# A change to a kernel

A Trainium2 kernel in Tile for eight cores. Each change is traced through the code before it is run; then its result is given, and at the end why.

## The inputs

From the reference program:

~~~python
D_MODEL = 1024
BATCH = 1
SEQ = 1024
DEPTH = 2
N_MIXERS = 2
EXPAND = 2
D_INNER = EXPAND * D_MODEL
A_CHUNK = 128
A_GROUPS = 8
A_GROUP_DIM = D_INNER // A_GROUPS
B_HEADDIM = 64
B_HEADS = D_INNER // B_HEADDIM
B_GROUPS = 8
B_HEADS_PER_GROUP = B_HEADS // B_GROUPS
B_STATE = 128
B_CONV = 4
B_CHUNK = 128
B_GN = B_GROUPS * B_STATE
B_CONV_DIM = D_INNER + 2 * B_GN
B_IN_DIM = D_INNER + B_CONV_DIM + B_HEADS
N_A_LAYERS = (DEPTH + 1) // N_MIXERS
N_B_LAYERS = DEPTH // N_MIXERS
NORM_EPS = 1e-6
LN_EPS = 1e-5
kernel_name = "hybrid_sgu_ssd_interleaved"
_drawn_inputs = setup_float32
def setup_float32(seed: int = 0) -> dict:
    key = jax.random.key(0)
    ks = jax.random.split(key, 20)
    f32 = jnp.float32
    nA, nB = N_A_LAYERS, N_B_LAYERS
    x = jax.random.normal(ks[0], (BATCH, SEQ, D_MODEL), f32)
    norm_w = 1.0 + 0.02 * jax.random.normal(ks[1], (DEPTH, D_MODEL), f32)
    final_norm_w = 1.0 + 0.02 * jax.random.normal(ks[2], (D_MODEL,), f32)
    a_w_in = jax.random.normal(ks[3], (nA, D_MODEL, 3 * D_INNER), f32) * D_MODEL ** -0.5
    a_ln_w = 1.0 + 0.02 * jax.random.normal(ks[4], (nA, D_INNER), f32)
    a_ln_b = 0.02 * jax.random.normal(ks[5], (nA, D_INNER), f32)
    a_w_s = jax.random.normal(ks[6], (nA, A_GROUPS, A_CHUNK, A_CHUNK), f32) * A_CHUNK ** -0.5
    a_b_s = 1.0 + 0.1 * jax.random.normal(ks[7], (nA, A_GROUPS, A_CHUNK), f32)
    a_w_out = jax.random.normal(ks[8], (nA, D_INNER, D_MODEL), f32) * D_INNER ** -0.5
    b_w_in = jax.random.normal(ks[9], (nB, D_MODEL, B_IN_DIM), f32) * D_MODEL ** -0.5
    b_conv_w = jax.random.normal(ks[10], (nB, B_CONV, B_CONV_DIM), f32) * B_CONV ** -0.5
    b_conv_b = 0.02 * jax.random.normal(ks[11], (nB, B_CONV_DIM), f32)
    dt0 = jnp.exp(jax.random.uniform(ks[12], (nB, B_HEADS), f32, np.log(1e-3), np.log(1e-1)))
    b_dt_bias = dt0 + jnp.log(-jnp.expm1(-dt0))
    b_a_log = jnp.log(jax.random.uniform(ks[13], (nB, B_HEADS), f32, 1.0, 16.0))
    b_d_skip = 1.0 + 0.1 * jax.random.normal(ks[14], (nB, B_HEADS), f32)
    b_norm_w = 1.0 + 0.02 * jax.random.normal(ks[15], (nB, D_INNER), f32)
    b_w_out = jax.random.normal(ks[16], (nB, D_INNER, D_MODEL), f32) * D_INNER ** -0.5
    return {"x": x, "norm_w": norm_w, "final_norm_w": final_norm_w,
            "a_w_in": a_w_in, "a_ln_w": a_ln_w, "a_ln_b": a_ln_b, "a_w_s": a_w_s, "a_b_s": a_b_s,
            "a_w_out": a_w_out,
            "b_w_in": b_w_in, "b_conv_w": b_conv_w, "b_conv_b": b_conv_b, "b_dt_bias": b_dt_bias,
            "b_a_log": b_a_log, "b_d_skip": b_d_skip, "b_norm_w": b_norm_w, "b_w_out": b_w_out}
def setup_float32(seed=0):
    import zlib
    import numpy as np
    out = dict(_drawn_inputs(seed))
    spreads = {}
    factors = {'final_norm_w': 2.783,
     'a_ln_w': 7.191,
     'a_ln_b': 6.761,
     'b_conv_b': 3.19,
     'b_norm_w': 4.342}
    for name, (base, spread) in spreads.items():
        noise = np.random.default_rng([zlib.crc32(name.encode()), seed]).standard_normal(out[name].shape)
        drawn = base * np.exp(spread * noise) if base else spread * noise
        out[name] = __import__('jax').numpy.asarray(drawn.astype(out[name].dtype))
    for name, factor in factors.items():
        out[name] = (out[name] * factor).astype(out[name].dtype)
    return out
def setup_inputs():
    return {k: jnp.asarray(v).astype(jnp.bfloat16) for k, v in setup_float32(0).items()}
~~~

## The kernel

This version passes the check below.

~~~python
import concourse.bass as bass
from concourse import mybir
ALL = ("core_a", "core_b", "hbm")
BF = mybir.dt.bfloat16
F32 = mybir.dt.float32
AF = mybir.ActivationFunctionType
OP = mybir.AluOpType
ET = mybir.EngineType
AX = mybir.AxisListType
PIECES = [(0, 256), (256, 256), (512, 256), (768, 256)]
def input_shard_spec():
    return {
        "x": (None, ALL, None),
        "a_w_out": (None, None, ALL),
        "b_w_out": (None, None, ALL),
    }
def kernel(tc, ins, outs):
    nc = tc.nc
    out = outs[0]
    V, S, G, T = nc.vector, nc.scalar, nc.gpsimd, nc.tensor
    import contextlib
    with contextlib.ExitStack() as st:
        pool = st.enter_context(tc.sbuf_pool(name="sb", bufs=1))
        wk = st.enter_context(tc.sbuf_pool(name="wk", bufs=3))
        ps = st.enter_context(tc.psum_pool(name="ps", bufs=1))
        def sb(name, shape, dt=BF):
            return pool.tile(shape, dt, name=name)
        def pmm(w=512):
            t = ps.tile([128, 512], F32, name="mm", tag="mm", bufs=4)
            return t
        xt = sb("xt", [128, 1024])
        nc.sync.dma_start(out=xt[:, 0:512], in_=ins["x"][0][:, 0:512])
        nc.scalar.dma_start(out=xt[:, 512:1024], in_=ins["x"][0][:, 512:1024])
        nwr = sb("nwr", [8, 128])
        nc.scalar.dma_start(out=nwr[:], in_=ins["norm_w"][0].rearrange("(k p) -> k p", p=128))
        S.preload_act_table_set("natural_log_exp_and_others")
        pid = nc.sync.partition_id()
        Q = nc.sync
        wv = sb("wv", [128, 8, 256])
        wzu = sb("wzu", [128, 8, 512])
        wao = sb("wao", [128, 16, 128])
        wz = sb("wz", [128, 8, 260])
        wxb = sb("wxb", [128, 8, 512])
        fwb = sb("fwb", [128, 128])
        wbo = sb("wbo", [128, 16, 128])
        awin = ins["a_w_in"][0].rearrange("(k p) n -> p k n", p=128)
        bwin = ins["b_w_in"][0].rearrange("(k p) n -> p k n", p=128)
        Q.dma_start(out=wv[:], in_=awin[:, :, bass.ds(pid * 256 + 4096, 256)])
        stg = sb("stg", [32, 128])
        rows = {}
        nr = [0]
        def prow(name, ap, n, pat=None):
            rows[name] = nr[0]
            d = stg[nr[0]:nr[0] + n, :]
            Q.dma_start(out=d, in_=ap)
            nr[0] += n
        def two(ap):
            return ap.rearrange("(i p) -> i p", p=128)
        wsr = sb("wsr", [128, 128])
        Q.dma_start(out=wsr[:], in_=ins["a_w_s"][0, bass.ds(pid, 1)].rearrange("o t s -> (o t) s"))
        lnbb = sb("lnbb", [128, 256])
        Q.dma_start(out=lnbb[:], in_=ins["a_ln_b"][:, bass.ds(pid * 256, 256)].to_broadcast([128, 256]))
        bsr = sb("bsr", [1, 128])
        Q.dma_start(out=bsr[:], in_=ins["a_b_s"][0, bass.ds(pid, 1), :])
        prow("lnw", two(ins["a_ln_w"][0, bass.ds(pid * 256, 256)]), 2)
        prow("nw1", two(ins["norm_w"][1, bass.ds(pid * 128, 128)]), 1)
        for tap in range(4):
            prow(f"cwx{tap}", two(ins["b_conv_w"][0, tap, bass.ds(pid * 256, 256)]), 2)
        prow("cwB", ins["b_conv_w"][0, :, bass.ds(pid * 128 + 2048, 128)], 4)
        prow("cwC", ins["b_conv_w"][0, :, bass.ds(pid * 128 + 3072, 128)], 4)
        prow("cbx", two(ins["b_conv_b"][0, bass.ds(pid * 256, 256)]), 2)
        prow("cbB", two(ins["b_conv_b"][0, bass.ds(pid * 128 + 2048, 128)]), 1)
        prow("cbC", two(ins["b_conv_b"][0, bass.ds(pid * 128 + 3072, 128)]), 1)
        bnwb = sb("bnwb", [128, 256])
        NR = nr[0]
        Q.dma_start(out=wzu[:, :, 0:256], in_=awin[:, :, bass.ds(pid * 256, 256)])
        Q.dma_start(out=wzu[:, :, 256:512], in_=awin[:, :, bass.ds(pid * 256 + 2048, 256)])
        hv = sb("hv", [128, 3, 4])
        def loadsA():
            V.memset(wao[0:1, 0, 0:1], 0.0)
            V.memset(wz[0:1, 0, 0:1], 0.0)
            Q.dma_start(out=wao[:], in_=ins["a_w_out"][0].rearrange("(k p) n -> p k n", p=128))
            Q.dma_start(out=wz[:, :, 0:256], in_=bwin[:, :, bass.ds(pid * 256, 256)])
            Q.dma_start(out=wz[:, :, 256:260], in_=bwin[:, :, bass.ds(pid * 4 + 6144, 4)])
            for i, nme in enumerate(("b_dt_bias", "b_a_log", "b_d_skip")):
                Q.dma_start(out=hv[:, i, :], in_=ins[nme][:, bass.ds(pid * 4, 4)].to_broadcast([128, 4]))
        def loadsB(part):
            if part == 0:
                V.memset(wxb[0:1, 0, 256:512], 0.0)
                Q.dma_start(out=wxb[:, :, 256:384], in_=bwin[:, :, bass.ds(pid * 128 + 4096, 128)])
                Q.dma_start(out=wxb[:, :, 384:512], in_=bwin[:, :, bass.ds(pid * 128 + 5120, 128)])
            else:
                V.memset(wxb[0:1, 0, 0:256], 0.0)
                Q.dma_start(out=wxb[:, :, 0:256], in_=bwin[:, :, bass.ds(pid * 256 + 2048, 256)])
        def loadsC():
            V.memset(fwb[0:1, 0:1], 0.0)
            V.memset(wbo[0:1, 0, 0:1], 0.0)
            V.memset(bnwb[0:1, 0:1], 0.0)
            Q.dma_start(out=bnwb[:], in_=ins["b_norm_w"][:, bass.ds(pid * 256, 256)].to_broadcast([128, 256]))
            Q.dma_start(out=fwb[:], in_=ins["final_norm_w"][bass.ds(pid * 128, 128)].unsqueeze(0).to_broadcast([128, 128]))
            Q.dma_start(out=wbo[:], in_=ins["b_w_out"][0].rearrange("(k p) n -> p k n", p=128))
        ident = sb("ident", [128, 128])
        ones = sb("ones", [128, 128])
        um = sb("um", [128, 128])
        t1m = sb("t1m", [128, 128])
        mhalf = sb("mhalf", [128, 16], F32)
        V.memset(ones[:], 1.0)
        V.memset(mhalf[:], -0.5)
        eps6 = sb("eps6", [128, 1], F32)
        V.memset(eps6[:], 1e-6)
        G.affine_select(out=um[:], in_=ones[:], compare_op=OP.is_ge, fill=0.0, base=0, pattern=[[1, 128]], channel_multiplier=-1)
        G.affine_select(out=ident[:], in_=um[:], compare_op=OP.is_ge, fill=0.0, base=0, pattern=[[-1, 128]], channel_multiplier=1)
        G.affine_select(out=t1m[:], in_=ones[:], compare_op=OP.is_gt, fill=0.0, base=0, pattern=[[-1, 128]], channel_multiplier=1)
        def warm(n):
            wrm = pmm()
            for _ in range(n):
                T.matmul(wrm[:].rearrange("p (a b) -> p a b", a=4), ones[:], ones[:].unsqueeze(1).to_broadcast([128, 4, 128]), start=True, stop=True)
        warm(9)
        NP = len(PIECES)
        xnT = [sb(f"xnT{h}", [128, 8, 4, 128]) for h in range(2)]
        x2 = sb("x2", [128, 8, 128])
        stg_all = sb("stg_all", [128, 8, 8, 6], F32)
        gA = [sb(f"gA{p}", [128, 8, 2, n]) for p, (t0, n) in enumerate(PIECES)]
        hst = [sb(f"hst{p}", [128, 8, n // 128], F32) for p, (t0, n) in enumerate(PIECES)]
        late = [sb(f"late{p}", [128, 8 * (n // 128) * 130]) for p, (t0, n) in enumerate(PIECES)]
        hnP = [late[p][:, 0:8 * n].rearrange("p (r t) -> p r t", r=8) for p, (t0, n) in enumerate(PIECES)]
        gB = gA
        fin = [late[p][:].rearrange("p (r c d) -> p r c d", r=8, d=130) for p, (t0, n) in enumerate(PIECES)]
        shared = [x2, stg_all, *xnT, *gA, *hst, *late]
        with tc.collective(replica_groups=[list(range(8))], shared_outs=[t[:] for t in shared], sems=len(shared) + 4 * NP) as cc:
            semit = iter(cc.sems)
            def send(dst, src, pat, repeat=True):
                s = next(semit)
                kw = {"repeat": pat} if repeat else {"rearrange": pat}
                inc = cc.remote_dma_broadcast_einops(dst, src, remote_sem=s, **kw)
                cc.wait_inc(s, inc, acquire=[dst])
            def rsqrt(dst, src, n, scale, eps):
                t = wk.tile([128, 16], F32, name="rsq", tag="rsq", bufs=4)
                G.tensor_scalar(out=t[:, 0:n], in0=src, scalar1=scale, scalar2=eps, op0=OP.mult, op1=OP.add)
                G.tensor_tensor(out=dst, in0=t[:, 0:n], in1=mhalf[:, 0:n], op=OP.pow)
            with tc.manual_schedule(engines={ET.PE, ET.DVE, ET.Activation, ET.Pool}):
                program(locals())
def program(L):
    class N:
        pass
    o = N()
    o.__dict__.update(L)
    nc, tc, out, V, S, G, T, wk, ps, sb, pmm, send, rsqrt = (o.nc, o.tc, o.out, o.V, o.S, o.G, o.T, o.wk, o.ps, o.sb, o.pmm, o.send, o.rsqrt)
    xt, wv, wzu, wao, wz, wxb, wbo = o.xt, o.wv, o.wzu, o.wao, o.wz, o.wxb, o.wbo
    ident, ones, um, t1m = o.ident, o.ones, o.um, o.t1m
    xnT, x2, stg_all, gA, hst, hnP, gB, fin, rows = o.xnT, o.x2, o.stg_all, o.gA, o.hst, o.hnP, o.gB, o.fin, o.rows
    NP = len(PIECES)
    def bk(kind, shape, dt):
        w = 1024 if dt == BF else 512
        a = ps.tile([128, w], dt, name="bk" + kind, tag="bk" + kind, bufs=1)
        n = 1
        for d in shape[1:]:
            n *= d
        a = a[0:shape[0], 0:n]
        if len(shape) == 3:
            a = a.rearrange("p (a b) -> p a b", b=shape[2])
        return a
    eps6 = o.eps6
    sq = sb("sq", [128, 1024])
    ss = sb("ss", [128, 5], F32)
    S.activation(sq[:, 0:512], xt[:, 0:512], AF.Square, scale=1.0 / 32, accum_out=ss[:, 0:1])
    V.scalar_tensor_tensor(out=sq[:, 512:1024], in0=xt[:, 512:1024], scalar=1.0 / 1024, in1=xt[:, 512:1024], op0=OP.mult, op1=OP.mult, accum_out=ss[:, 1:2])
    S.activation(ss[:, 2:3], ss[:, 0:1], AF.Identity, bias=eps6[:])
    S.activation(ss[:, 3:4], ss[:, 1:2], AF.Ln, bias=ss[:, 2:3])
    S.activation(ss[:, 4:5], ss[:, 3:4], AF.Exp, scale=-0.5)
    xn = sb("xn", [128, 1024])
    xnl = [sb(f"xnl{h}", [128, 512]) for h in range(2)]
    for h in range(2):
        V.tensor_scalar(out=xn[:, h * 512:(h + 1) * 512], in0=xt[:, h * 512:(h + 1) * 512], scalar1=ss[:, 4:5], scalar2=None, op0=OP.mult)
    tpn = bk('st', [128, 8], BF)
    T.transpose(tpn, o.nwr[:], ident[0:8, 0:8])
    nw0 = sb("nw0", [128, 8])
    V.tensor_copy(nw0[:], tpn)
    for h in range(2):
        tp = bk(('sm', 'tr')[h], [128, 512], BF)
        for k in range(4):
            T.transpose(tp[:, k * 128:(k + 1) * 128], xn[:, (h * 4 + k) * 128:(h * 4 + k + 1) * 128], ident[:])
        for j in (0, 2):
            xq = xnl[h][:].rearrange("p (k t) -> p k t", k=4)[:, j:j + 2]
            V.tensor_tensor(out=xq, in0=tp.rearrange("p (k t) -> p k t", k=4)[:, j:j + 2], in1=nw0[:, h * 4 + j:h * 4 + j + 2].unsqueeze(2).to_broadcast([128, 2, 128]), op=OP.mult)
            send(xnT[h][:, :, j:j + 2, :], xq, "R p k t -> S p R k t")
    send(x2[:], xt[:].rearrange("p (s d) -> p s d", s=8), "R p S d -> S p R d", repeat=False)
    NR = o.NR
    tpw = bk('y', [128, 128], BF)
    T.transpose(tpw, o.wsr[:], ident[:])
    wsT = sb("wsT", [128, 128])
    V.tensor_tensor(out=wsT[:], in0=tpw, in1=um[:], op=OP.mult)
    Ct = sb("Ct", [128, 2, 128])
    for i in range(2):
        cps = bk(('sm', 'st')[i], [128, 128], F32)
        T.matmul(cps, o.lnbb[:, i * 128:(i + 1) * 128], wsT[:], start=True, stop=False)
        T.matmul(cps, ones[0:1, :], o.bsr[:], start=False, stop=True)
        S.copy(Ct[:, i, :], cps)
    vraw = sb("vraw", [128, 8, 256])
    vhat = sb("vhat", [128, 8, 256])
    st_l = sb("st_l", [128, 8, 6], F32)
    def vmm(p, b, ks):
        for c_ in range(2):
            for k in ks:
                T.matmul(p[:, c_ * 256:(c_ + 1) * 256], xnT[k // 4][:, b * 2 + c_, k % 4, :], wv[:, k, :], start=(k == 0 and c_ == 0), stop=(k == 7), skip_group_check=True)
    def vev(p, b):
        for c_ in range(2):
            V.bn_stats(st_l[:, b * 2 + c_, :], p[:, c_ * 256:(c_ + 1) * 256])
        S.copy(vraw[:, 2 * b:2 * b + 2, :], p[:].rearrange("p (c d) -> p c d", c=2))
    o.warm(2)
    pv_ = [pmm() for _ in range(4)]
    for ks in ((0, 1), (2, 3)):
        for b in range(4):
            vmm(pv_[b], b, ks)
    def pv(name, i=0):
        c = rows[name] + i
        return prm[:, c:c + 1]
    dg = sb("dg", [128, 4, 4, 128])
    def mkdg(ct):
        for tap in range(4):
            col = pv(f"cwx{tap}", ct) if ct < 2 else pv("cwB" if ct == 2 else "cwC", tap)
            V.tensor_scalar(out=dg[:, ct, tap, :], in0=ident[:], scalar1=col, scalar2=None, op0=OP.mult)
    prm = sb("prm", [128, NR], F32)
    for b in range(4):
        vmm(pv_[b], b, range(4, 8))
        vev(pv_[b], b)
        if b == 2:
            tps = bk('tr', [128, NR], BF)
            T.transpose(tps, o.stg[0:NR, :], ident[0:NR, 0:NR])
    send(stg_all[:], st_l[:], "R p c s -> S p R c s")
    S.preload_act_table(AF.Silu)
    o.loadsA()
    V.tensor_copy(prm[:], tps)
    mkdg(0)
    mkdg(1)
    mv = sb("mv", [128, 8, 2], F32)
    rv = sb("rv", [128, 8], F32)
    def lnf(p):
        for c in (2 * p, 2 * p + 1):
            V.bn_aggr(mv[:, c, :], stg_all[:, :, c, :])
        rsqrt(rv[:, 2 * p:2 * p + 2], mv[:, 2 * p:2 * p + 2, 1], 2, 1.0, 1e-5)
        for c in (2 * p, 2 * p + 1):
            V.tensor_scalar(out=vhat[:, c, :], in0=vraw[:, c, :], scalar1=mv[:, c, 0:1], scalar2=rv[:, c:c + 1], op0=OP.subtract, op1=OP.mult)
    zus = {}
    def zu(p):
        t0, n = PIECES[p]
        c0, ncn = t0 // 128, n // 128
        zs = wk.tile([128, 2, n], BF, name="zsA", tag="zsA", bufs=2)
        us = wk.tile([128, 2, n], BF, name="usA", tag="usA", bufs=2)
        zus[p] = us
        qs = []
        for ct in range(4):
            q = pmm()
            qs.append(q)
            for k in range(8):
                T.matmul(q[:, 0:n].rearrange("p (c t) -> p c t", t=128), wzu[:, k, ct * 128:(ct + 1) * 128], xnT[k // 4][:, c0:c0 + ncn, k % 4, :], start=(k == 0), stop=(k == 7))
            if ct < 2:
                S.activation(zs[:, ct, :], q[:, 0:n], AF.Silu)
            else:
                V.tensor_tensor(out=us[:, ct - 2, :], in0=q[:, 0:n], in1=zs[:, ct - 2, :], op=OP.mult)
    def mix(p):
        t0, n = PIECES[p]
        c0, ncn = t0 // 128, n // 128
        us = zus[p]
        gsrc = wk.tile([128, 2, n], BF, name="gsA", tag="gsA", bufs=3)
        for i in range(2):
            q = pmm()
            for c in range(ncn):
                T.matmul(q[:, c * 128:(c + 1) * 128], vhat[:, c0 + c, i * 128:(i + 1) * 128], wsT[:], start=True, stop=True)
            m = wk.tile([128, n], BF, name="mA", tag="mA", bufs=2)
            V.scalar_tensor_tensor(out=m[:].rearrange("p (c t) -> p c t", t=128), in0=q[:, 0:n].rearrange("p (c t) -> p c t", t=128), scalar=pv("lnw", i), in1=Ct[:, i, :].unsqueeze(1).to_broadcast([128, ncn, 128]), op0=OP.mult, op1=OP.add)
            V.tensor_tensor(out=gsrc[:, i, :], in0=m[:], in1=us[:, i, :], op=OP.mult)
        send(gA[p][:], gsrc[:], "R p i t -> S p R i t")
    hb = sb("hb", [128, 1024])
    hsqs, hrs, Rbs = {}, {}, {}
    def aout(p):
        t0, n = PIECES[p]
        c0, ncn = t0 // 128, n // 128
        q = pmm()
        for c in range(ncn):
            T.matmul(q[:, c * 128:(c + 1) * 128], x2[:, c0 + c, :], ident[:], start=(c == 0), stop=False, skip_group_check=True)
        for k in range(16):
            T.matmul(q[:, 0:n], wao[:, k, :], gA[p][:, k // 2, k % 2, :], start=False, stop=(k == 15), skip_group_check=True)
        hw = wk.tile([128, n], BF, name="hw", tag="hw", bufs=2)
        V.tensor_scalar(out=hw[:], in0=q[:, 0:n], scalar1=pv("nw1"), scalar2=None, op0=OP.mult)
        hsq = wk.tile([128, n], BF, name="hsq", tag="hsq", bufs=2)
        S.activation(hsq[:], q[:, 0:n], AF.Square)
        S.copy(hb[:, t0:t0 + n], q[:, 0:n])
        hsqs[p] = hsq
        send(hnP[p], hw[:], "R p t -> S p R t")
    def hsum(p):
        t0, n = PIECES[p]
        ncn = n // 128
        sp = bk('sm', [128, 4], F32)
        for c in range(ncn):
            T.matmul(sp[:, c:c + 1], hsqs[p][:, c * 128:(c + 1) * 128], ones[:, 0:1], start=True, stop=True)
        hl = wk.tile([128, 4], F32, name="hl", tag="hl", bufs=2)
        V.tensor_copy(hl[:, 0:ncn], sp[:, 0:ncn])
        send(hst[p][:], hl[:, 0:ncn], "R p c -> S p R c")
    def hrstd(p):
        t0, n = PIECES[p]
        ncn = n // 128
        hss = wk.tile([128, 4], F32, name="hss", tag="hss", bufs=2)
        V.tensor_reduce(out=hss[:, 0:ncn], in_=hst[p][:].rearrange("p r c -> p c r"), axis=AX.X, op=OP.add)
        hr = wk.tile([128, 4], F32, name="hr", tag="hr", bufs=4)
        rsqrt(hr[:, 0:ncn], hss[:, 0:ncn], ncn, 1.0 / 1024, 1e-6)
        hrs[p] = [hr, None]
    def hdg(p):
        t0, n = PIECES[p]
        hr = hrs[p][0]
        dgr = wk.tile([128, n], BF, name="dgr", tag="dgr", bufs=2)
        for c in range(n // 128):
            V.tensor_scalar(out=dgr[:, c * 128:(c + 1) * 128], in0=ident[:], scalar1=hr[:, c:c + 1], scalar2=None, op0=OP.mult)
        hrs[p][1] = dgr
    def hR(p):
        t0, n = PIECES[p]
        rp = pmm()
        T.matmul(rp[:, 0:n], ones[:], hrs[p][1][:], start=True, stop=True)
        Rb = wk.tile([128, n], F32, name="Rb", tag="Rb", bufs=2)
        S.copy(Rb[:], rp[:, 0:n])
        Rbs[p] = Rb
    def bconst():
        hvf = sb("hvf", [128, 3, 4], F32)
        V.tensor_copy(hvf[:], o.hv[:])
        dsk = sb("dsk", [128, 2], F32)
        for i in range(2):
            G.tensor_copy(dsk[0:64, i:i + 1], hvf[0:64, 2, 2 * i:2 * i + 1])
            G.tensor_copy(dsk[64:128, i:i + 1], hvf[64:128, 2, 2 * i + 1:2 * i + 2])
        dgD = sb("dgD", [128, 2, 128])
        for i in range(2):
            G.tensor_scalar(out=dgD[:, i, :], in0=ident[:], scalar1=dsk[:, i:i + 1], scalar2=None, op0=OP.mult)
        o.hvf, o.dgD = hvf, dgD
    lnf(0)
    zu(0)
    mix(0)
    o.loadsB(0)
    lnf(1)
    zu(1)
    mix(1)
    o.loadsB(1)
    mkdg(2)
    lnf(2)
    bconst()
    zu(2)
    mix(2)
    lnf(3)
    mkdg(3)
    aout(0)
    zu(3)
    hsum(0)
    mix(3)
    aout(1)
    hrstd(0)
    hdg(0)
    aout(2)
    hsum(1)
    hR(0)
    hvf, dgD = o.hvf, o.dgD
    pre = sb("pre", [128, 4, 1028])
    V.memset(pre[:, :, 0:3], 0.0)
    prev = sb("prev", [128, 256], F32)
    prevb = sb("prevb", [128, 256])
    prevb7 = sb("prevb7", [128, 256])
    one1 = sb("one1", [128, 1], F32)
    V.memset(one1[:], 1.0)
    nA = sb("nA", [128, 4], F32)
    st = [dict() for _ in range(NP)]
    chs = [dict() for _ in range(8)]
    def zdt(p, c):
        D = st[p]
        if c == 0:
            D["z"] = wk.tile([128, 2, 256], BF, name="zB", tag="zB", bufs=2)
            D["zr"] = wk.tile([128, 2, 256], BF, name="zr", tag="zr", bufs=2)
            D["dtr"] = wk.tile([128, 2, 4], F32, name="dtr", tag="dtr", bufs=2)
        q = pmm()
        for k in range(8):
            T.matmul(q[:, 0:260], hnP[p][:, k, c * 128:(c + 1) * 128], wz[:, k, :], start=(k == 0), stop=(k == 7))
        rc = hrs[p][0][:, c:c + 1]
        V.scalar_tensor_tensor(out=D["dtr"][:, c, :], in0=q[:, 256:260], scalar=rc, in1=hvf[:, 0, :], op0=OP.mult, op1=OP.add)
        S.activation(D["zr"][:, c, :], q[:, 0:256], AF.Copy, scale=rc)
    def dts(p):
        D = st[p]
        m4 = 8
        def w4(name, k=1, dt=F32):
            return wk.tile([128, m4 * k], dt, name=name, tag=name, bufs=2)
        dflat = D["dtr"][:].rearrange("p c j -> p (c j)")
        if p == 0:
            S.activation(nA[:], hvf[:, 1, :], AF.Exp)
            V.tensor_scalar(out=nA[:], in0=nA[:], scalar1=-1.0, scalar2=None, op0=OP.mult)
        na = w4("na")
        V.scalar_tensor_tensor(out=na[:], in0=dflat, scalar=-1.0, in1=dflat, op0=OP.mult, op1=OP.min)
        e1 = w4("e1")
        S.activation(e1[:], na[:], AF.Exp)
        l1 = w4("l1")
        S.activation(l1[:], e1[:], AF.Ln, bias=1.0)
        D["dtp"] = dtp = w4("dtp", 2)
        V.scalar_tensor_tensor(out=dtp[:, 0:m4], in0=dflat, scalar=0.0, in1=l1[:], op0=OP.max, op1=OP.add)
        dA = w4("dA")
        V.tensor_tensor(out=dA[:].rearrange("p (c j) -> p c j", j=4), in0=dtp[:, 0:m4].rearrange("p (c j) -> p c j", j=4), in1=nA[:].unsqueeze(1).to_broadcast([128, 2, 4]), op=OP.mult)
        D["dAh"] = dAh = w4("dAh", 1, BF)
        D["dAl"] = dAl = w4("dAl", 1, BF)
        V.tensor_copy(dAh[:], dA[:])
        V.tensor_tensor(out=dAl[:], in0=dA[:], in1=dAh[:], op=OP.subtract)
        D["sr"] = []
        for c in range(2):
            sr = wk.tile([128, 4, 128], BF, name="sr", tag="sr", bufs=4)
            G.tensor_tensor(out=sr[:], in0=um[:].unsqueeze(1).to_broadcast([128, 4, 128]), in1=dAh[:, c * 4:c * 4 + 4].unsqueeze(2).to_broadcast([128, 4, 128]), op=OP.mult)
            D["sr"].append(sr)
    def dcs(p):
        D = st[p]
        cs = bk("sm", [128, 3, 8], F32)
        for h, dAx in enumerate((D["dAh"], D["dAl"])):
            for i, Lm in enumerate((um, t1m, ones)):
                T.matmul(cs[:, i, :], Lm[:], dAx[:], start=(h == 0 and i == 0), stop=(h == 1), skip_group_check=True)
        ec = wk.tile([128, 3, 8], F32, name="ec", tag="ec", bufs=2)
        S.activation(ec[:], cs, AF.Exp)
        D["ec"] = ec
    def dtp2(p):
        D = st[p]
        V.tensor_tensor(out=D["dtp"][:, 8:16], in0=D["dtp"][:, 0:8], in1=D["ec"][:, 1, :], op=OP.mult)
    def dseg(p, c):
        D = st[p]
        if c == 0:
            D["dec"] = wk.tile([128, 2, 4, 128], BF, name="dec", tag="dec", bufs=2)
        sg = pmm()
        T.matmul(sg[:], t1m[:], D["sr"][c][:].rearrange("p j l -> p (j l)"), start=True, stop=True)
        S.activation(D["dec"][:, c].rearrange("p j l -> p (j l)"), sg[:], AF.Exp)
    def xmm(p, cts):
        t0, n = PIECES[p]
        for ct in cts:
            q = pmm()
            for k in range(8):
                T.matmul(q[:, 0:n], wxb[:, k, ct * 128:(ct + 1) * 128], hnP[p][:, k, :], start=(k == 0), stop=(k == 7))
            V.tensor_tensor(out=pre[:, ct, 3 + t0:3 + t0 + n], in0=q[:, 0:n], in1=Rbs[p][:], op=OP.mult)
    def conv(p, cts):
        t0, n = PIECES[p]
        D = st[p]
        if "xc" not in D:
            D["xc"] = wk.tile([128, 4, n], BF, name="xc", tag="xc", bufs=2)
        xc = D["xc"]
        for ct in cts:
            q2 = pmm()
            for tap in range(4):
                T.matmul(q2[:, 0:n], dg[:, ct, tap, :], pre[:, ct, t0 + tap:t0 + tap + n], start=(tap == 0), stop=(tap == 3))
            cb = pv("cbx", ct) if ct < 2 else pv("cbB" if ct == 2 else "cbC")
            S.activation(xc[:, ct, :], q2[:, 0:n], AF.Silu, bias=cb)
    def zsilu(p):
        S.activation(st[p]["z"][:], st[p]["zr"][:], AF.Silu)
    def set6():
        S.preload_act_table_set("natural_log_exp_and_others")
    def set18():
        S.preload_act_table(AF.Silu)
    def b4(ap):
        return ap.unsqueeze(2).to_broadcast([128, 4, 64])
    def r4(ap):
        return ap.rearrange("p (j d) -> p j d", j=4)
    def s1a(p):
        D = st[p]
        xc = D["xc"]
        cb = bk("sm", [128, 2, 128], F32)
        tb = bk("y", [128, 2, 128], BF)
        for c in range(2):
            T.matmul(cb[:, c, :], xc[:, 2, c * 128:(c + 1) * 128], xc[:, 3, c * 128:(c + 1) * 128], start=True, stop=True)
        for c in range(2):
            T.transpose(tb[:, c, :], xc[:, 2, c * 128:(c + 1) * 128], ident[:])
        D["tb"] = tb
        cbm = wk.tile([128, 2, 128], BF, name="cbm", tag="cbm", bufs=1)
        V.tensor_tensor(out=cbm[:], in0=cb, in1=um[:].unsqueeze(1).to_broadcast([128, 2, 128]), op=OP.mult)
        D["wT"] = wT = wk.tile([128, 2, 4, 128], BF, name="wT", tag="wT", bufs=2)
        if p < NP - 1:
            V.tensor_tensor(out=wT[:], in0=D["dec"][:], in1=cbm[:].unsqueeze(2).to_broadcast([128, 2, 4, 128]), op=OP.mult)
        else:
            for c, E in ((0, V), (1, G)):
                E.tensor_tensor(out=wT[:, c], in0=D["dec"][:, c], in1=cbm[:, c].unsqueeze(1).to_broadcast([128, 4, 128]), op=OP.mult)
    def s1b(p):
        D = st[p]
        xc = D["xc"]
        tp = bk("st", [128, 2, 256], BF)
        for c in range(2):
            for i in range(2):
                T.transpose(tp[:, c, i * 128:(i + 1) * 128], xc[:, i, c * 128:(c + 1) * 128], ident[:])
        D["xtok"] = xtok = wk.tile([128, 2, 128], BF, name="xtok", tag="xtok", bufs=2)
        S.copy(xtok[:], D["tb"])
        D["xd"] = xd = wk.tile([128, 2, 2, 256], BF, name="xd", tag="xd", bufs=2)
        for c in range(2):
            dp = D["dtp"][:].rearrange("p (a m) -> p a m", a=2)[:, :, c * 4:c * 4 + 4]
            V.tensor_tensor(out=xd[:, c].rearrange("p a (j d) -> p a j d", j=4), in0=r4(tp[:, c, 0:256]).unsqueeze(1).to_broadcast([128, 2, 4, 64]), in1=dp.unsqueeze(3).to_broadcast([128, 2, 4, 64]), op=OP.mult)
        D["g"] = wk.tile([128, 2, 256], BF, name="g", tag="g", bufs=2)
        D["gs"] = wk.tile([128, 4], F32, name="gs", tag="gs", bufs=2)
        D["gn"] = wk.tile([128, 2, 256], BF, name="gn", tag="gn", bufs=2)
    def s0(cg):
        p, c = cg // 2, cg % 2
        if 0 < cg < 7:
            G.tensor_tensor(out=r4(prev[:]), in0=r4(prev[:]), in1=b4(st[p]["ec"][:, 2, c * 4:c * 4 + 4]), op=OP.mult)
    def stmm(p):
        D = st[p]
        D["stp"] = stp = bk("st" if p < NP - 1 else "sm", [128, 2, 256], F32)
        for c in range(2 if p < NP - 1 else 1):
            T.matmul(stp[:, c, :], D["xtok"][:, c, :], D["xd"][:, c, 1, :], start=True, stop=True)
    def ymm(cg):
        p, c = cg // 2, cg % 2
        D = st[p]
        sl = slice(c * 128, (c + 1) * 128)
        xc, xd, wT = D["xc"], D["xd"], D["wT"]
        D["y%d" % c] = y = bk("tr" if c and cg < 7 else "y", [128, 512], F32) if cg < 7 else pmm()
        for j in range(4):
            T.matmul(y[:, j * 64:(j + 1) * 64], wT[:, c, j, :], xd[:, c, 0, j * 64:(j + 1) * 64], start=(j == 0), stop=False, skip_group_check=True)
        for i in range(2):
            T.matmul(y[:, i * 128:(i + 1) * 128], xc[:, i, sl], dgD[:, i, :], start=False, stop=True, skip_group_check=True)
        if cg == 7:
            return
        yoff(cg)
    def yoff(cg):
        p, c = cg // 2, cg % 2
        D = st[p]
        if cg > 0:
            T.matmul(D["y%d" % c][:, 256:512], D["xc"][:, 3, c * 128:(c + 1) * 128], (prevb if cg < 7 else prevb7)[:], start=False, stop=True, skip_group_check=True)
    def prevup(cg):
        p, c = cg // 2, cg % 2
        stp = st[p]["stp"]
        if cg == 6:
            V.tensor_tensor(out=prevb7[:], in0=prev[:], in1=stp[:, c, :], op=OP.add)
            return
        if cg == 0:
            V.tensor_copy(prev[:], stp[:, c, :])
        else:
            V.tensor_tensor(out=prev[:], in0=prev[:], in1=stp[:, c, :], op=OP.add)
        S.copy(prevb[:], prev[:])
    def yev(cg, mid=None):
        p, c = cg // 2, cg % 2
        D = st[p]
        y, ec = D["y%d" % c], D["ec"]
        g = D["g"][:, c, :]
        if cg > 0:
            yo = wk.tile([128, 256], F32, name="yo", tag="yo", bufs=2)
            V.tensor_tensor(out=r4(yo[:]), in0=r4(y[:, 256:512]), in1=b4(ec[:, 0, c * 4:c * 4 + 4]), op=OP.mult)
            if mid is not None:
                mid()
            yb = wk.tile([128, 256], BF, name="yb", tag="yb", bufs=2)
            V.tensor_tensor(out=yb[:], in0=yo[:], in1=y[:, 0:256], op=OP.add)
            V.tensor_tensor(out=g, in0=yb[:], in1=D["z"][:, c, :], op=OP.mult)
        else:
            V.tensor_tensor(out=g, in0=y[:, 0:256], in1=D["z"][:, c, :], op=OP.mult)
    def sqs(cg):
        p, c = cg // 2, cg % 2
        D = st[p]
        gq = wk.tile([128, 256], BF, name="gq", tag="gq", bufs=2)
        g = D["g"][:, c, :]
        if c and cg < 7:
            V.scalar_tensor_tensor(out=gq[:], in0=g, scalar=1.0, in1=g, op0=OP.mult, op1=OP.mult, accum_out=D["gs"][:, c:c + 1])
        else:
            S.activation(gq[:], g, AF.Square, accum_out=D["gs"][:, c:c + 1])
    def lrsqrt(dst, src, n, scale):
        t = wk.tile([128, 16], F32, name="lrs", tag="lrs", bufs=4)
        S.activation(t[:, 0:n], src, AF.Ln, scale=scale, bias=eps6[:])
        S.activation(dst, t[:, 0:n], AF.Exp, scale=-0.5)
    def grs(p, cs):
        D = st[p]
        c0, c1 = cs[0], cs[-1] + 1
        dst, src = D["gs"][:, 2 + c0:2 + c1], D["gs"][:, c0:c1]
        if p < NP - 1:
            rsqrt(dst, src, c1 - c0, 1.0 / 256, 1e-6)
        else:
            lrsqrt(dst, src, c1 - c0, 1.0 / 256)
    def gnorm(cg):
        p, c = cg // 2, cg % 2
        D = st[p]
        V.scalar_tensor_tensor(out=D["gn"][:, c, :], in0=D["g"][:, c, :], scalar=D["gs"][:, 2 + c:3 + c], in1=o.bnwb[:], op0=OP.mult, op1=OP.mult)
    def s4(p, cs):
        D = st[p]
        m = len(cs)
        c0, c1 = cs[0], cs[-1] + 1
        if c0 == 0:
            D["gsrc"] = wk.tile([128, 2, 256], BF, name="gsB", tag="gsB", bufs=2)
        tg = bk("tr", [128, 2, m * 128], BF)
        for c in cs:
            for i in range(2):
                T.transpose(tg[:, i, (c - c0) * 128:(c - c0 + 1) * 128], D["gn"][:, c, i * 128:(i + 1) * 128], ident[:])
        sl = slice(c0 * 128, c1 * 128)
        if p == NP - 1 and c0 == 0:
            V.tensor_copy(D["gsrc"][:, :, sl], tg)
        else:
            S.copy(D["gsrc"][:, :, sl], tg)
        send(gB[p][:, :, :, sl], D["gsrc"][:, :, sl], "R p i t -> S p R i t")
    def bout(p, c, ks=range(16)):
        t0, n = PIECES[p]
        D = st[p]
        if ks[0] == 0:
            if c == 0:
                D["msg"] = wk.tile([128, 2, 130], BF, name="msg", tag="msg", bufs=2)
            D["bq%d" % c] = q = pmm()
            T.matmul(q[:, 0:128], hb[:, t0 + c * 128:t0 + (c + 1) * 128], ident[:], start=True, stop=False)
        q = D["bq%d" % c]
        for k in ks:
            T.matmul(q[:, 0:128], gB[p][:, k // 2, k % 2, c * 128:(c + 1) * 128], wbo[:, k, :], start=False, stop=(k == 15))
    def bev(p, c, part=2):
        msg, q = st[p]["msg"], st[p]["bq%d" % c]
        if part != 1:
            V.tensor_tensor(out=msg[:, c, 0:128], in0=q[:, 0:128], in1=o.fwb[:], op=OP.mult)
        if part == 0:
            return
        fq = wk.tile([128, 128], BF, name="fq", tag="fq", bufs=2)
        S.activation(fq[:], q[:, 0:128], AF.Square, accum_out=msg[:, c, 128:130].bitcast(F32))
    def bsend(p, cs=(0, 1)):
        c0, c1 = cs[0], cs[-1] + 1
        send(fin[p][:, :, c0:c1, :].bitcast(F32), st[p]["msg"][:, c0:c1, :].bitcast(F32), "R p c d -> S p R c d")
    def finA(p, cs=(0, 1), act=True):
        fss = wk.tile([128, 4], F32, name="fss", tag="fss", bufs=4)
        k = len(cs)
        c0, c1 = cs[0], cs[-1] + 1
        V.tensor_reduce(out=fss[:, 0:k].unsqueeze(2), in_=fin[p][:, :, c0:c1, 128:130].bitcast(F32).rearrange("p r c o -> p c (r o)"), axis=AX.X, op=OP.add)
        fr = wk.tile([128, 4], F32, name="fr", tag="fr", bufs=4)
        for i, c in enumerate(cs):
            st[p]["fr%d" % c] = fr[:, i:i + 1]
        if act:
            lrsqrt(fr[:, 0:k], fss[:, 0:k], k, 1.0 / 1024)
        else:
            rsqrt(fr[:, 0:k], fss[:, 0:k], k, 1.0 / 1024, 1e-6)
    def finB(p, cs=(0, 1)):
        t0, n = PIECES[p]
        for i, c in enumerate(cs):
            ot = wk.tile([128, 8, 128], BF, name="ot", tag="ot", bufs=6)
            V.tensor_scalar(out=ot[:], in0=fin[p][:, :, c, 0:128], scalar1=st[p]["fr%d" % c], scalar2=None, op0=OP.mult)
            nc.sync.dma_start(out=out[0, t0 + c * 128:t0 + (c + 1) * 128, :], in_=ot[:].rearrange("p r d -> p (r d)"))
    set6()
    for p in range(NP):
        a = 2 * (p - 1)
        q = p - 1
        if p == 0 or p > 2:
            zdt(p, 0)
        zdt(p, 1)
        dts(p)
        if p == 0:
            aout(3)
        xmm(p, (2, 3))
        if p == 1:
            o.loadsC()
        if p:
            stmm(q)
            ymm(a)
            prevup(a)
            yev(a)
            sqs(a)
        else:
            hrstd(1)
            hsum(2)
        xmm(p, (0,))
        dcs(p)
        if p:
            s0(a + 1)
        else:
            hsum(3)
        if p == NP - 1:
            finA(0, act=False)
        dseg(p, 0)
        if p:
            ymm(a + 1)
        dseg(p, 1)
        if p:
            prevup(a + 1)
        set18()
        if p:
            yev(a + 1)
            if p == NP - 1:
                s0(2 * p)
                sqs(a + 1)
                grs(q, (0, 1))
        else:
            hdg(1)
            hrstd(2)
        xmm(p, (1,))
        if 0 < p < NP - 1:
            sqs(a + 1)
        dtp2(p)
        if 0 < p < NP - 1:
            grs(q, (0, 1))
        conv(p, (2, 3))
        if p == NP - 1:
            finB(0)
        if p:
            gnorm(a)
            gnorm(a + 1)
        else:
            hR(1)
            hdg(2)
            hrstd(3)
        conv(p, (0, 1))
        if p == NP - 1:
            s1a(p)
        if p == NP - 1:
            bout(p - 2, 0, range(8))
        elif p > 1:
            bout(p - 2, 0)
        else:
            zdt(p + 1, 0)
        if p == NP - 1:
            s1b(p)
            bout(p - 2, 0, range(8, 16))
            s4(q, (0, 1))
        else:
            if p:
                s4(q, (0, 1))
            if p > 1:
                bev(p - 2, 0)
            s1a(p)
            s1b(p)
        zsilu(p)
        set6()
        if p < NP - 1:
            s0(2 * p)
        if p == 0:
            hR(2)
            hdg(3)
        if p == 1:
            hR(3)
        if p == 2:
            bout(p - 2, 1)
            bev(p - 2, 1)
            bsend(p - 2)
    stmm(3)
    ymm(6)
    ymm(7)
    bout(1, 1, range(8))
    prevup(6)
    yoff(7)
    bout(1, 1, range(8, 16))
    yev(6, lambda: bev(1, 0))
    sqs(6)
    grs(3, (0,))
    yev(7, lambda: bev(1, 1))
    bsend(1)
    o.warm(3)
    sqs(7)
    gnorm(6)
    s4(3, (0,))
    bout(2, 0)
    grs(3, (1,))
    gnorm(7)
    s4(3, (1,))
    bev(2, 0)
    bout(2, 1)
    bev(2, 1)
    bsend(2)
    finA(1)
    o.warm(1)
    bout(3, 0)
    bev(3, 0)
    bsend(3, (0,))
    finB(1, (0,))
    bout(3, 1)
    bev(3, 1)
    bsend(3, (1,))
    finB(1, (1,))
    finA(2)
    finB(2)
    finA(3, (0,))
    finB(3, (0,))
    finA(3, (1,))
    finB(3, (1,))
~~~

## The check

Each version is built for the chip and then run in the instruction-level simulator with its race detector on. The run must end, and the outputs must be finite and agree with the reference within bounds. A version can fail by a data race, a semaphore race, a deadlock, NaN or inf, wrong values, a read of memory that it has not written, or a refusal by the build. The simulator fills memory that was never written with NaN and refuses most reads of bytes that still belong to an earlier tile. Tile gives a tile its slot at its first write; tiles of one tag take their slots in the order in which the code first writes them, while other ready work may be reordered; a deadlock over slots is found when the kernel is built. The race detector takes semaphore waits and drains, with what follows from them, as order. Queue order serves between TensorE's matmuls and transposes, except in the row-tile case below; on another engine it does not order a compute instruction's write after an earlier compute instruction's read, whatever the distance. It also counts as data races, when nothing orders them, two engines on one PSUM bank and 32-partition quadrant, reads included; two matmuls from different row tiles of one tiling mode into one bank and quadrant; and two Pool instructions in which different Q7 cores both read or both write the same 16 partitions, the cores being counted from each operand's start partition. A wait on an engine's compute instruction covers its earlier compute instructions. Most reads of SBUF or PSUM bytes last written under another tensor's name are refused, padding included.

## Change 1, to the kernel above

~~~diff
--- before.py
+++ after.py
@@ -383,7 +383,8 @@
         m4 = 8
         def w4(name, k=1, dt=F32):
             return wk.tile([128, m4 * k], dt, name=name, tag=name, bufs=2)
-        dflat = D["dtr"][:].rearrange("p c j -> p (c j)")
+        D["w4"] = w4
+        D["dflat"] = dflat = D["dtr"][:].rearrange("p c j -> p (c j)")
         if p == 0:
             S.activation(nA[:], hvf[:, 1, :], AF.Exp)
             V.tensor_scalar(out=nA[:], in0=nA[:], scalar1=-1.0, scalar2=None, op0=OP.mult)
@@ -393,6 +394,10 @@
         S.activation(e1[:], na[:], AF.Exp)
         l1 = w4("l1")
         S.activation(l1[:], e1[:], AF.Ln, bias=1.0)
+        D["l1"] = l1
+    def dtsB(p):
+        D = st[p]
+        m4, w4, dflat, l1 = 8, D["w4"], D["dflat"], D["l1"]
         D["dtp"] = dtp = w4("dtp", 2)
         V.scalar_tensor_tensor(out=dtp[:, 0:m4], in0=dflat, scalar=0.0, in1=l1[:], op0=OP.max, op1=OP.add)
         dA = w4("dA")
@@ -401,6 +406,9 @@
         D["dAl"] = dAl = w4("dAl", 1, BF)
         V.tensor_copy(dAh[:], dA[:])
         V.tensor_tensor(out=dAl[:], in0=dA[:], in1=dAh[:], op=OP.subtract)
+    def dtsC(p):
+        D = st[p]
+        dAh = D["dAh"]
         D["sr"] = []
         for c in range(2):
             sr = wk.tile([128, 4, 128], BF, name="sr", tag="sr", bufs=4)
@@ -444,6 +452,32 @@
                 T.matmul(q2[:, 0:n], dg[:, ct, tap, :], pre[:, ct, t0 + tap:t0 + tap + n], start=(tap == 0), stop=(tap == 3))
             cb = pv("cbx", ct) if ct < 2 else pv("cbB" if ct == 2 else "cbC")
             S.activation(xc[:, ct, :], q2[:, 0:n], AF.Silu, bias=cb)
+    def pcw(ct, tap):
+        return pv("cwB" if ct == 2 else "cwC", tap)
+    def convB(p, part):
+        t0, n = PIECES[p]
+        if part == 0:
+            st[p]["cvB"] = acc = wk.tile([128, n], F32, name="cvB", tag="cvB", bufs=1)
+            V.tensor_scalar(out=acc[:], in0=pre[:, 2, t0:t0 + n], scalar1=pcw(2, 0), scalar2=None, op0=OP.mult)
+        acc = st[p]["cvB"]
+        for tap in ((1,), (2, 3))[part]:
+            V.scalar_tensor_tensor(out=acc[:], in0=pre[:, 2, t0 + tap:t0 + tap + n], scalar=pcw(2, tap), in1=acc[:], op0=OP.mult, op1=OP.add)
+    def convC(p, part):
+        t0, n = PIECES[p]
+        if part == 0:
+            st[p]["cvC"] = pr = wk.tile([128, 4, n], F32, name="cvC", tag="cvC", bufs=1)
+            for tap in range(4):
+                G.tensor_tensor(out=pr[:, tap], in0=pre[:, 3, t0 + tap:t0 + tap + n], in1=pcw(3, tap).to_broadcast([128, n]), op=OP.mult)
+            return
+        pr = st[p]["cvC"]
+        G.tensor_tensor(out=pr[:, 0:2], in0=pr[:, 0:2], in1=pr[:, 2:4], op=OP.add)
+        G.tensor_tensor(out=pr[:, 0], in0=pr[:, 0], in1=pr[:, 1], op=OP.add)
+    def silBC(p):
+        D = st[p]
+        n = PIECES[p][1]
+        D["xc"] = xc = wk.tile([128, 4, n], BF, name="xc", tag="xc", bufs=2)
+        S.activation(xc[:, 2, :], D["cvB"][:], AF.Silu, bias=pv("cbB"))
+        S.activation(xc[:, 3, :], D["cvC"][:, 0], AF.Silu, bias=pv("cbC"))
     def zsilu(p):
         S.activation(st[p]["z"][:], st[p]["zr"][:], AF.Silu)
     def set6():
@@ -623,100 +657,130 @@
             V.tensor_scalar(out=ot[:], in0=fin[p][:, :, c, 0:128], scalar1=st[p]["fr%d" % c], scalar2=None, op0=OP.mult)
             nc.sync.dma_start(out=out[0, t0 + c * 128:t0 + (c + 1) * 128, :], in_=ot[:].rearrange("p r d -> p (r d)"))
     set6()
-    for p in range(NP):
+    zdt(0, 0)
+    zdt(0, 1)
+    dts(0)
+    dtsB(0)
+    dtsC(0)
+    aout(3)
+    xmm(0, (2, 3))
+    hrstd(1)
+    hsum(2)
+    convB(0, 0)
+    dcs(0)
+    xmm(0, (0,))
+    hsum(3)
+    convC(0, 0)
+    convB(0, 1)
+    hdg(1)
+    zdt(1, 0)
+    zdt(1, 1)
+    dts(1)
+    dseg(0, 0)
+    dseg(0, 1)
+    dtsB(1)
+    hrstd(2)
+    convC(0, 1)
+    xmm(0, (1,))
+    hrstd(3)
+    dtsC(1)
+    set18()
+    dtp2(0)
+    hR(1)
+    silBC(0)
+    hdg(2)
+    conv(0, (0, 1))
+    hR(2)
+    hdg(3)
+    s1a(0)
+    zsilu(0)
+    s1b(0)
+    hR(3)
+    set6()
+    for p in (1, 2):
         a = 2 * (p - 1)
         q = p - 1
-        if p == 0 or p > 2:
-            zdt(p, 0)
-        zdt(p, 1)
-        dts(p)
-        if p == 0:
-            aout(3)
-        xmm(p, (2, 3))
+        zdt(p + 1, 0)
+        stmm(q)
+        ymm(a)
+        prevup(a)
         if p == 1:
             o.loadsC()
-        if p:
-            stmm(q)
-            ymm(a)
-            prevup(a)
-            yev(a)
-            sqs(a)
-        else:
-            hrstd(1)
-            hsum(2)
-        xmm(p, (0,))
+        s0(a + 1)
+        yev(a)
+        xmm(p, (2, 3))
+        sqs(a)
         dcs(p)
-        if p:
-            s0(a + 1)
-        else:
-            hsum(3)
-        if p == NP - 1:
-            finA(0, act=False)
+        ymm(a + 1)
+        prevup(a + 1)
+        convC(p, 0)
+        zdt(p + 1, 1)
+        yev(a + 1)
+        dts(p + 1)
+        sqs(a + 1)
         dseg(p, 0)
-        if p:
-            ymm(a + 1)
         dseg(p, 1)
-        if p:
-            prevup(a + 1)
         set18()
-        if p:
-            yev(a + 1)
-            if p == NP - 1:
-                s0(2 * p)
-                sqs(a + 1)
-                grs(q, (0, 1))
-        else:
-            hdg(1)
-            hrstd(2)
-        xmm(p, (1,))
-        if 0 < p < NP - 1:
-            sqs(a + 1)
+        convB(p, 0)
+        dtsB(p + 1)
+        grs(q, (0, 1))
+        convB(p, 1)
+        s0(2 * p)
+        convC(p, 1)
+        xmm(p, (0, 1))
+        dtsC(p + 1)
         dtp2(p)
-        if 0 < p < NP - 1:
-            grs(q, (0, 1))
-        conv(p, (2, 3))
-        if p == NP - 1:
-            finB(0)
-        if p:
-            gnorm(a)
-            gnorm(a + 1)
-        else:
-            hR(1)
-            hdg(2)
-            hrstd(3)
+        gnorm(a)
+        gnorm(a + 1)
+        zsilu(p)
+        silBC(p)
+        if p > 1:
+            bout(p - 2, 0)
         conv(p, (0, 1))
-        if p == NP - 1:
-            s1a(p)
-        if p == NP - 1:
-            bout(p - 2, 0, range(8))
-        elif p > 1:
-            bout(p - 2, 0)
-        else:
-            zdt(p + 1, 0)
-        if p == NP - 1:
-            s1b(p)
-            bout(p - 2, 0, range(8, 16))
-            s4(q, (0, 1))
-        else:
-            if p:
-                s4(q, (0, 1))
-            if p > 1:
-                bev(p - 2, 0)
-            s1a(p)
-            s1b(p)
-        zsilu(p)
-        set6()
-        if p < NP - 1:
-            s0(2 * p)
-        if p == 0:
-            hR(2)
-            hdg(3)
-        if p == 1:
-            hR(3)
-        if p == 2:
+        if p > 1:
+            bev(p - 2, 0)
+        s4(q, (0, 1))
+        if p > 1:
             bout(p - 2, 1)
+        s1a(p)
+        s1b(p)
+        if p > 1:
             bev(p - 2, 1)
             bsend(p - 2)
+        set6()
+    stmm(2)
+    ymm(4)
+    prevup(4)
+    s0(5)
+    yev(4)
+    xmm(3, (2, 3))
+    sqs(4)
+    dcs(3)
+    ymm(5)
+    prevup(5)
+    dseg(3, 0)
+    dseg(3, 1)
+    yev(5)
+    sqs(5)
+    grs(2, (0, 1))
+    finA(0, act=False)
+    s0(6)
+    xmm(3, (0,))
+    set18()
+    xmm(3, (1,))
+    dtp2(3)
+    gnorm(4)
+    gnorm(5)
+    conv(3, (2, 3))
+    s4(2, (0, 1))
+    conv(3, (0, 1))
+    zsilu(3)
+    s1a(3)
+    finB(0)
+    bout(1, 0, range(8))
+    s1b(3)
+    bout(1, 0, range(8, 16))
+    set6()
     stmm(3)
     ymm(6)
     ymm(7)
~~~

### Trace

**1. Hunks in order.**
- `dts` is cut in three. `dts` ends at `l1`. `dtsB` makes `dtp`, `dA`, `dAh`, `dAl` on Vector, and `dtsC` makes `sr` on Pool. Tags and bufs are unchanged.
- New `convB` runs on Vector into F32 `cvB` [128,256], bufs=1. New `convC` runs on Pool into F32 `cvC` [128,4,256], bufs=1. New `silBC` allocates `xc` and writes ct 2 and 3 on Scalar.
- The main loop is unrolled. Piece 0 is a prologue, pieces 1 and 2 a loop, piece 3 a tail. `zdt`, `dts` and `dtsB` of p+1 move ahead. All of `hR(1)`, `hR(2)`, `hR(3)` now sit in the prologue, where `hR(3)` used to be under `if p == 1`, after that trip's `conv`.

**2. Space.** The growth is 1024 + 4096 = 5120 bytes per partition, so the total is needed, with each tile rounded up to 32 bytes.
- Constant pool: weights and inputs to `wbo` 35392; `stg` to `bnwb` 1792; `hv`, masks, `mhalf`, `eps6` 1152; `xnT` 16384; `x2` and `stg_all` 3584; `gA` 32768; `hst` 256; `late` 16640; `sq` to `nw0` 6208; `wsT` to `dg` 13248; `prm` (NR=23), `mv`, `rv`, `hb` 2240; `hvf`, `dsk`, `dgD` 608; `pre` to `nA` 10336. Sum 140608.
- `wk`: `rsq` to `Rb` 13568; `zB`, `zr`, `sr`, `dec`, `xc` 16384; `cbm` to `gn` 13824; `yo` to `ot` 20032; small tiles 1600; the new pair 5120. Sum 70528.
- Total 211136. The Trainium skill's SBUF page gives about 208 KiB usable, 212992 bytes. It fits with 1856 bytes left on this rounding.

**3. Operand legality of the new instructions.** `convC` has in0 in `pre` (SBUF bf16), in1 a broadcast `prm` column (SBUF F32), out in SBUF F32. Pool touches no PSUM here. `convB` reads SBUF with a [P,1] F32 scalar, and its in-place accumulation keeps the same element order. All operands start at partition 0, so no quadrant mismatch arises.

**4. First writers of the new reads.** `prm` is written by `V.tensor_copy(prm[:], tps)` long before. `pre[:, 2]` and `pre[:, 3]` come from `xmm(p, (2, 3))`, which precedes `convB(p,0)` and `convC(p,0)` in all of p=0, 1, 2. Columns 0 to 2 come from `V.memset(pre[:, :, 0:3], 0.0)`, and the halo of later pieces from the previous piece's `xmm`. For p=3 the old `conv(3, (2, 3))` remains and makes its own `xc`. In p=0 to 2 `silBC(p)` sets `D["xc"]` before `conv(p, (0, 1))`, which finds it present. No unwritten read.

**5. Single-buffered `cvB` and `cvC`.** Trip 0 writes them, `silBC(0)` reads them, and trip 1 writes again after `silBC(0)` in code order. Trip 2 repeats the pattern. Each release precedes the next claim in code order.

**6. The moved piece-ahead tiles.** `dtr`, `na`, `l1`, `dtp` have bufs=2. In trip p=1, `zdt(2,0)` makes the third `dtr`, needing the slot of piece 0, whose last readers were `dts(0)` and `dtsB(0)`. `dtsB(2)` claims the slot of `dtp(0)`, last read in `s1b(0)`. `sr` has four slots: `dtsC(2)` reuses piece 0's pair, read by `dseg(0,·)`. These close in code order.

**7. `dgr`, bufs=2.** The order is `hdg(0)`, `hR(0)`, `hdg(1)`, `hR(1)`, `hdg(2)`, `hR(2)`, `hdg(3)`, `hR(3)`. `hdg(3)` needs the slot of `dgr(1)`, read by the matmul of `hR(1)` earlier. Closed.

**8. `Rb`, bufs=2.** Is a slot free for each? The allocation reads `Rb = wk.tile([128, n], F32, name="Rb", tag="Rb", bufs=2)`, first written by `S.copy(Rb[:], rp[:, 0:n])`. Its only reader is `V.tensor_tensor(out=pre[:, ct, ...], in0=q[:, 0:n], in1=Rbs[p][:], ...)` in `xmm(p, ...)`.
- `Rb(0)`: slot 0, read by `xmm(0, (2, 3))`, `(0,)`, `(1,)`.
- `Rb(1)`: slot 1, written at the prologue's `hR(1)`.
- `Rb(2)`: `hR(2)` comes after `xmm(0, (1,))`, so slot 0 is free.
- `Rb(3)`: `hR(3)` needs a slot while `Rb(1)` and `Rb(2)` are both unread. `Rb(1)` is freed only after `xmm(1, (2, 3))` and `xmm(1, (0, 1))`, both in the later p=1 trip.

So the Scalar copy of `hR(3)` waits for Vector's last multiply in `xmm(1, (0, 1))`.

**9. Can that multiply be reached?** `tc.manual_schedule(engines={ET.PE, ET.DVE, ET.Activation, ET.Pool})` covers Scalar, so that queue is taken to keep code order, with everything after the copy stuck behind it. That includes `S.activation(D["zr"]...)` of `zdt(2, 0)` and `S.copy(prevb[:], prev[:])` of `prevup(0)`.

TensorE needs `mm`, bufs=4. The successive claims from there are `hR(3)`'s `rp`, `zdt(2,0)`'s `q`, then the two of `xmm(1, (2, 3))`. The next claim is `zdt(2,1)`'s `q`, which needs the slot of `rp`, and `rp` is released only by the stuck copy. Even earlier, `ymm(1)` calls `yoff(1)`, which reads `prevb`, written by the stuck Scalar queue. TensorE thus stops before `xmm(1, (0, 1))`, so its multiply never runs. The cycle closes: copy of `Rb(3)` → `xmm(1, (0, 1))` on Vector → its matmuls → `yoff(1)` → `S.copy(prevb)` → copy of `Rb(3)`.

**10. Does something loosen the cycle?** The diff leaves the `Rb` bufs alone, and no `Rb` of piece 1 is read in the prologue. The old placement under `if p == 1` came after all `xmm(1, ...)`, so it had a free slot.

**11. Remaining places.** `hsq` (bufs=2): `aout(3)` claims the slot of piece 1, read by `hsum(1)` already. `bk("sm")` in `hsum(2)`, `dcs(0)`, `hsum(3)` is claimed and drained in turn. `prev` on Pool in `s0` alternates with Vector's `prevup`, and Tile tracks those accesses.

**12. Weighing.** The space is tight but fits, and the new convolution operands are legal and written. The fault met first is the `Rb` ring: three tiles of two slots live at `hR(3)`. It holds whenever the queues keep code order and would be found while the kernel is built. The forecast is a slot deadlock.

Verdict before the run: it deadlocks (chance of passing: 4 in 100).

### Result

The version deadlocked.

~~~text
concourse.bass_interp.DeadlockException: Deadlock detected!
Tile Rb_1017 (needed by I-1018, InstTensorCopy from kernel.py::320) is waiting for a slot of tag 'Rb' (without tag= or offset=, a tile's tag is its name) of pool 'wk' (bufs=2); all of that tag's slots are held by Rb_964, Rb_986.
If the tiles on a line above must be live at the same time, raise bufs= for their tag or give some of them another tag.
Core 0, ins I-1019, InstLoadActFuncSet from kernel.py::484 deadlocked waiting for instruction I-1018, InstTensorCopy from kernel.py::320 to start in instruction I-1019
Core 0, ins I-1033, InstActivation from kernel.py::380 deadlocked waiting for instruction I-1019, InstLoadActFuncSet from kernel.py::484 to start in instruction I-1033
Core 0, ins I-1045, InstTensorCopy from kernel.py::562 deadlocked waiting for instruction I-1033, InstActivation from kernel.py::380 to start in instruction I-1045
Core 0, ins I-1052, InstTensorTensor from kernel.py::528 deadlocked waiting for instruction I-1045, InstTensorCopy from kernel.py::562 to complete in instruction I-1052
Core 0, ins I-1075, InstActivation from kernel.py::586 deadlocked waiting for instruction I-1045, InstTensorCopy from kernel.py::562 to start in instruction I-1075
Core 0, ins I-1084, InstActivation from kernel.py::424 deadlocked waiting for instruction I-1075, InstActivation from kernel.py::586 to start in instruction I-1084
Core 0, ins I-1092, InstMatmult from kernel.py::551 deadlocked waiting for instruction I-1045, InstTensorCopy from kernel.py::562 to complete in instruction I-1092
Core 0, ins I-1093, InstTensorTensor from kernel.py::561 deadlocked waiting for instruction I-1052, InstTensorTensor from kernel.py::528 to complete in instruction I-1093
Core 0, ins I-1093, InstTensorTensor from kernel.py::561 deadlocked waiting for instruction I-1045, InstTensorCopy from kernel.py::562 to complete in instruction I-1093
Core 0, ins I-1094, InstTensorCopy from kernel.py
~~~

## Trying a fix

Steps 8 and 9 found this fault. Rb_964 and Rb_986, pieces 1 and 2, hold both slots; Rb_1017 is piece 3, whose copy I-1018 in the prologue's `hR(3)` needs one. Piece 1's slot comes free only after `xmm(1, (0, 1))`, so `hR(3)` belongs behind that call.

~~~diff
--- before.py
+++ after.py
@@ -696,5 +696,4 @@
     zsilu(0)
     s1b(0)
-    hR(3)
     set6()
     for p in (1, 2):
@@ -729,4 +728,6 @@
         convC(p, 1)
         xmm(p, (0, 1))
+        if p == 1:
+            hR(3)
         dtsC(p + 1)
         dtp2(p)
~~~

At the new place every reader of `Rb` of piece 1 precedes the claim, and piece 3's first reader, `xmm(3, (2, 3))`, follows it. `dgr` of piece 3 is ready from `hdg(3)`. No bytes are added, so about 1,700 stay free; a third buffer would leave about 670. The other rings, `dtr`, `zr`, `l1`, `dtp`, `sr`, `ec`, `xc` and `mm`, close in code order. What remains is a fault hidden in the new Pool convolution. Chance of passing: 87 in 100.

The patched version passed the check.

The run confirms that the slot deadlock is gone and that no other fault shows in the check; the patched version was not run on a chip. The patch cures the fault: `hR(3)` now claims its `Rb` slot after that slot's last reader in code order. It gives up the early place of `hR(3)` in the prologue and keeps the rest of the change. `bufs=3` on `Rb` is another place to mend, untested.

## Why change 1 failed

Once all slots of a tag are held, the next tile of that tag can claim one only when an earlier tile has been released, and under `tc.manual_schedule` that release must not itself wait for the claim or for work queued behind it. The rule comes from `bufs=2` in the `Rb` allocation and from the kept queue order. Before the change, `hR(3)` stood under `if p == 1:` after all of `xmm(1, ...)`, so two slots sufficed.

On a chip. The build stops while the instructions are being ordered, so no program exists and nothing reaches a chip.

The trace in hindsight. The forecast was right, and by the real cause. Steps 8 and 9 decided it: step 8 counted the unread tiles at the claim, and step 9 closed the cycle through `prevb` and `yoff(1)`. Step 8 holds, and so does the cycle of step 9.

One side claim in step 9 is false: that `zdt(2,1)`'s `q` "needs the slot of `rp`". Any free slot of the tag serves, and Vector frees the two `mm` tiles of `xmm(1, (2, 3))` without waiting for the stuck copy. The verdict does not need that link, since `yoff(1)` blocks earlier.

Step 2's 211136 recounts correctly. The patched version allocates nothing more, so that total stands.

To carry over. When a tile's producer is moved earlier, count the tiles of that tag that still have a use to come at each new claim. If they already fill `bufs`, check whether the last use that frees a slot waits, directly or through other engines, for the claiming instruction or for anything behind it in its queue.
